# A change to a kernel

A Trainium2 kernel in raw Bass. Each change is traced through the code before it is run; then its result is given, and at the end why.

## The inputs

From the reference program:

~~~python
D_MODEL = 2048
BATCH = 1
SEQ = 256
DEPTH = 2
N_MIXERS = 2
N_META = 16
BLOCK = 128
WINDOW = 128
A_HEAD_DIM = 64
A_Q_HEADS = D_MODEL // A_HEAD_DIM
A_KV_HEADS = A_Q_HEADS // 8
A_GROUP = A_Q_HEADS // A_KV_HEADS
A_WIDTH = A_Q_HEADS * A_HEAD_DIM
A_KV_WIDTH = A_KV_HEADS * A_HEAD_DIM
A_IN = 2 * A_WIDTH + 2 * A_KV_WIDTH
B_HEAD_DIM = 128
B_HEADS = D_MODEL // B_HEAD_DIM
B_WIDTH = B_HEADS * B_HEAD_DIM
B_IN = 4 * B_WIDTH
B_PAD = BLOCK - N_META
N_BUCKETS = 32
MAX_DISTANCE = 128
N_A_LAYERS = (DEPTH + 1) // 2
N_B_LAYERS = DEPTH // 2
DEEPNORM_ALPHA = (2.0 * DEPTH) ** 0.25
DEEPNORM_BETA = (8.0 * DEPTH) ** -0.25
LN_EPS = 1e-5
NEG = -1e30
kernel_name = "hybrid_swa_sink_stickbreak_deepnorm"
_drawn_inputs = setup_inputs
def setup_inputs(seed: int = 0) -> dict:
    key = jax.random.key(seed)
    ks = jax.random.split(key, 10)
    f32 = jnp.float32
    nrm = jax.random.normal
    x = nrm(ks[0], (BATCH, SEQ, D_MODEL), f32)
    meta_tokens = nrm(ks[1], (N_META, D_MODEL), f32)
    rel_bias = 0.5 * nrm(ks[2], (N_BUCKETS, A_Q_HEADS), f32)
    w_in_a = nrm(ks[3], (N_A_LAYERS, D_MODEL, A_IN), f32) * D_MODEL ** -0.5
    sinks_a = 0.5 * nrm(ks[4], (N_A_LAYERS, A_Q_HEADS), f32)
    w_out_a = nrm(ks[5], (N_A_LAYERS, A_WIDTH, D_MODEL), f32) * (A_WIDTH ** -0.5 * DEEPNORM_BETA)
    w_in_b = nrm(ks[6], (N_B_LAYERS, D_MODEL, B_IN), f32) * D_MODEL ** -0.5
    w_out_b = nrm(ks[7], (N_B_LAYERS, B_WIDTH, D_MODEL), f32) * (B_WIDTH ** -0.5 * DEEPNORM_BETA)
    ln_g = 1.0 + 0.02 * nrm(ks[8], (DEPTH, D_MODEL), f32)
    ln_b = 0.02 * nrm(ks[9], (DEPTH, D_MODEL), f32)
    return {"x": x, "meta_tokens": meta_tokens, "rel_bias": rel_bias,
            "w_in_a": w_in_a, "sinks_a": sinks_a, "w_out_a": w_out_a,
            "w_in_b": w_in_b, "w_out_b": w_out_b, "ln_g": ln_g, "ln_b": ln_b}
def setup_inputs(seed=0):
    import zlib
    import numpy as np
    out = dict(_drawn_inputs(seed))
    spreads = {}
    factors = {'rel_bias': 3.276, 'sinks_a': 35.307}
    for name, (base, spread) in spreads.items():
        noise = np.random.default_rng([zlib.crc32(name.encode()), seed]).standard_normal(out[name].shape)
        drawn = base * np.exp(spread * noise) if base else spread * noise
        out[name] = __import__('jax').numpy.asarray(drawn.astype(out[name].dtype))
    for name, factor in factors.items():
        out[name] = (out[name] * factor).astype(out[name].dtype)
    return out
~~~

## The kernel

This version passes the check below. Parts that the changes do not touch are left out, as marked.

~~~python
import numpy as np
import concourse.bass as bass
from concourse import mybir
from contextlib import ExitStack
D = 2048
META = 16
SEQ = 256
T = META + SEQ
BLK = 128
KT = D // 128
HALF = KT // 2
CW = 256
ALPHA = (2.0 * 2) ** 0.25
EPS = 1e-5
NEG = -1e30
A_HD = 64
A_SCALE = A_HD ** -0.5
B_SCALE = 128 ** -0.5
N_BUCKETS = 32
LOC = 384
# ... lines 21 to 27 stand in the diff
P_K, P_V, P_Q0 = 0, 1, 2
A_ITERS = 8
P_OUT_A = P_Q0 + 2 * A_ITERS
P_B = P_OUT_A + D // CW
B_ITERS = 8
P_OUT_B = P_B + 4 * B_ITERS
N_PAIRS = P_OUT_B + D // CW
N_CHUNKS = 2 * N_PAIRS
RAW_SLOTS = 2
# ... lines 37 to 39 left out
def trunk(nc, xT, chunks, rel_bias, sinks, onehot, tab_mask, consts, ln_cols, ln_rows, table, out):
    f32, f32r = mybir.dt.float32, mybir.dt.float32r
    ALU, ACT, AX = mybir.AluOpType, mybir.ActivationFunctionType, mybir.AxisListType
    with ExitStack() as ctx:
        def sb(name, shape, dt=f32):
            return ctx.enter_context(nc.sbuf_tensor(name, shape, dt))
        def sem(name):
            return ctx.enter_context(nc.semaphore(name))
        raw = sb("raw", [128, RAW_SLOTS, HALF, CW])
        w_hi = sb("w_hi", [128, SPLIT_SLOTS, HALF, CW], f32r)
        w_lo = sb("w_lo", [128, SPLIT_SLOTS, HALF, CW], f32r)
        h = sb("h", [128, KT, T])
        x_hi = sb("x_hi", [128, KT, T], f32r)
        x_lo = sb("x_lo", [128, KT, T], f32r)
        og_hi = sb("og_hi", [128, KT, T], f32r)
        og_lo = sb("og_lo", [128, KT, T], f32r)
        ident = sb("ident", [128, 128])
        ident_r = sb("ident_r", [128, 128], f32r)
        mask_r = sb("mask_r", [128, 256 + 2 * META], f32r)
        neg_upper_r = sb("neg_upper_r", [128, 128], f32r)
# ... lines 60 to 67 stand in the diff
        small = sb("small", [128, 7, 12])
        row_max, neg_max, sink_exp, row_sum, denom, rinv, sink_shift = (small[:, n, :] for n in range(7))
        bn_out = mean_w[:, 0:96].rearrange("p (a b c) -> p a b c", b=D // CW, c=6)
        bn_mv = mean_w[:, 96:104].rearrange("p (a b) -> p a b", b=4)
        work = sb("work", [128, WORK])
        def carve(sizes):
            at, views = 0, {}
            for name, shape in sizes:
                n = int(np.prod(shape))
                v = work[:, at:at + n]
                if len(shape) == 2:
                    v = v.rearrange("p (a b) -> p a b", b=shape[1])
                if len(shape) == 3:
                    v = v.rearrange("p (a b c) -> p a b c", b=shape[1], c=shape[2])
                views[name] = v
                at += n
            assert at <= WORK, (at, WORK)
            return views
        a = carve([("q", (2, T)), ("gate", (2, T)), ("og", (T,)), ("kT", (2, T)), ("V", (2, 256)), ("VL", (256,)),
                   ("V_cur", (2, 128)), ("VL_cur", (128,)), ("bias", (4, SW)), ("t", (4, SW)),
                   ("pt", (2, SW)), ("neg_sink", (A_ITERS * 12,))])
        neg_sink = a["neg_sink"]
        setup = carve([("skip", (2 * HALF * CW,)), ("onehot", (TAB,)), ("mask", (TAB,)), ("rel", (N_BUCKETS,)),
# ... lines 91 to 104 stand in the diff
        v_acc_0 = (bank[4], bank[7])
        spin_bank = bank[7]
        raw_loaded = [sem(f"raw_loaded{s}") for s in range(RAW_SLOTS)]
        hi_ready, lo_ready, half_used = sem("hi_ready"), sem("lo_ready"), sem("half_used")
        tile_full = [sem("tile_full0"), sem("tile_full1")]
        tile_free = [sem("tile_free0"), sem("tile_free1")]
        x_loaded = [sem(f"x_loaded{n}") for n in range(5)]
        kv_loaded = [sem(f"kv_loaded{n}") for n in range(9)]
        kv_hi, kv_lo = sem("kv_hi"), sem("kv_lo")
# ... lines 114 to 123 left out
        pt_ready, pt_copied, pv_done = sem("pt_ready"), sem("pt_copied"), sem("pv_done")
        gate_exp, o_read, og_hi_ready, og_lo_ready = (sem("gate_exp"), sem("o_read"), sem("og_hi_ready"),
# ... lines 126 to 130 left out
        z_ready, sp_abs, sp_exp, sp_ln = sem("z_ready"), sem("sp_abs"), sem("sp_exp"), sem("sp_ln")
        sp_ready, sp_hi_ready, sp_lo_ready = sem("sp_ready"), sem("sp_hi_ready"), sem("sp_lo_ready")
        tail_ready, vtb_ready, vb_copied = sem("tail_ready"), sem("vtb_ready"), sem("vb_copied")
# ... lines 134 to 156 left out
        def _(sp):
            def load(n, slot):
                sp.dma_start(raw[:, slot, :, :].rearrange("p t c -> p (t c)"), chunks[n]) \
                  .then_inc(raw_loaded[slot], 16)
            for n, cut in enumerate(X_PARTS):
                if n >= X_EARLY:
                    sp.dma_start(h[:, slice(*cut), :], xT[:, slice(*cut), :]).then_inc(x_loaded[n], 16)
                for m in KV_ORDER[n]:
# ... lines 165 to 172 left out
                    sp.dma_start(dst, src).then_inc(kv_loaded[m], 16)
            for s in range(RAW_SLOTS):
                sp.wait_ge(kv_lo, (3, 5)[s])
                load(2 * RAW_SLOTS + s, s)
            with sp.Fori(3, N_CHUNKS // RAW_SLOTS) as r:
                for s in range(RAW_SLOTS):
                    sp.wait_ge(lo_ready, RAW_SLOTS * (r - 1) + s - 3)
                    load(RAW_SLOTS * r + s, s)
            for j in range(2):
                for c in range(4):
                    sp.wait_ge(out_ready, 4 * j + c + 1)
                    sp.dma_start(out[j * 128:(j + 1) * 128, c * 512:(c + 1) * 512],
                                 f["r"][:, j, c * 512:(c + 1) * 512]).then_inc(stored, 16)
            sp.wait_ge(stored, 16 * 8)
        @block.tensor
        def _(pe):
            mm = nc.tensor.matmul
            def project(P, m_hi, m_lo, cols, x_from=None, between=None, token_major=False, late=None,
                        banks=None, free_at=None):
                for half in range(2):
# ... lines 193 to 195 left out
                    for u, k in order:
# ... lines 197 to 199 left out
                        if kt == 0 and not banks:
                            pe.wait_ge(tile_free[u], P if free_at is None else free_at)
# ... lines 202 to 204 left out
                        part = slice(u * 128, u * 128 + 128)
# ... lines 206 to 213 left out
                        for n, (l, r) in enumerate(terms):
                            last = mm(o, l, r, start=(kt == 0 and n == 0), stop=(kt == KT - 1 and n == 2))
                        if half == 0 and (u, k) == order[-1]:
                            last.then_inc(half_used, 1)
                        if kt == KT - 1:
                            last.then_inc(tile_full[u], 1)
                    if half == 0 and between:
                        between()
            ALL, SEQ_COLS = slice(0, T), slice(META, T)
            zeros = small.rearrange("p a b -> p (a b)")
            pe.wait_ge(sink_ready, 1)
            for _ in range(SPINS_0):
                mm(o_a[0:84, 0:84], zeros, zeros, start=True, stop=True)
            def first_terms(chunk, u, k):
                kt = k + HALF * (chunk // 2)
                o = (acc, v_acc)[chunk % 2][u][:, 0:T]
                whi, wlo = (w[:, chunk, k, u * 128:u * 128 + 128] for w in (w_hi, w_lo))
                mm(o, whi, x_hi[:, kt, :], start=(kt == 0), stop=False)
                mm(o, whi, x_lo[:, kt, :], start=False, stop=False)
                return mm(o, wlo, x_hi[:, kt, :], start=False, stop=(kt == KT - 1))
# ... lines 234 to 236 left out
            for k in range(HALF):
# ... lines 238 to 240 left out
                for chunk in range(2):
                    for u in range(2):
                        last = first_terms(chunk, u, k)
            last.then_inc(half_used, 1)
            for k in range(HALF):
# ... lines 246 to 248 left out
                for u in range(2):
                    last = first_terms(2, u, k)
                    if k == HALF - 1:
                        last.then_inc(tile_full[u], 1)
            for u in range(2):
                for k in range(HALF):
                    if u == 0 and k % 4 == 0:
                        pe.wait_ge(kv_lo, len(KV_PARTS) + 3 + k // 4)
                    last = first_terms(3, u, k)
                    if (u, k) == (0, 0):
                        last.then_inc(half_used, 1)
                last.then_inc(tile_full[u], 1)
            def table():
                pe.wait_ge(setup_loaded, 16 * 5)
                mm(tab_bank[0:32, 0:LOC], setup["rel"][0:32, :], setup["onehot"][0:32, 0:LOC],
                   start=True, stop=True)
                mm(o_a[0:32, 0:T], setup["rel"][0:32, :], setup["onehot"][0:32, LOC:TAB],
# ... lines 266 to 271 left out
            def turn_value_a(u):
                pe.wait_ge(tile_free[u], P_V + 1)
                vT = a["gate"][:, u, :]
                nc.tensor.transpose(pt_bank[u][:, 0:128], vT[:, 0:128], ident[:])
                nc.tensor.transpose(pt_bank[u][:, 128:256], vT[:, 128:256], ident[:])
                nc.tensor.transpose(pt_bank[u][0:16, 256:384], vT[:, 256:272], ident[:]).then_inc(vt_ready, 1)
            project(P_Q0, x_hi, x_lo, ALL, between=values_a, late=table, free_at=P_K + 1)
            def scores_of(i, u):
# ... lines 280 to 284 left out
                for rows, (lo, n), q_cut in ((128, (0, 272), slice(0, 128)), (128, (272, 144), slice(128, 256)),
                                             (16, (416, 16), slice(256, 272))):
                    for step, (q, k) in enumerate(((q_hi, k_hi_cur), (q_hi, k_lo_cur), (q_lo, k_hi_cur))):
                        for h2 in range(2):
                            part = slice(64 * h2, 64 * h2 + 64)
                            m = mm(scores[h2][0:rows, lo:lo + n], q[part, u, q_cut], k[part, 0:n],
# ... lines 291 to 293 left out
            def turn_a(i, pair):
                n = 2 * i + pair
                for b in range(2):
# ... lines 297 to 301 left out
                    nc.tensor.transpose(x[:, 0:128], t[:, 0:128], ident[:])
                    nc.tensor.transpose(x[:, 128:PT_M], t[:, 272:400], ident[:])
                    nc.tensor.transpose(x[:, PT_K1:PT_T], t[:, 128:256], ident[:])
                for b in range(2):
                    x, t = pt_bank[b], a["t"][:, 2 * pair + b, :]
                    mm(x[0:16, PT_M:PT_K1], t[:, 416:432], ident[:, 0:16], start=True, stop=True)
                    mm(x[0:16, PT_T:PT_K2], t[:, 400:416], ident[:, 0:16], start=True, stop=True)
                    mm(x[0:16, PT_K2:SW], t[:, 256:272], ident[:, 0:16], start=True, stop=True).then_inc(pt_ready, 1)
            def value_a(i, pair):
# ... lines 311 to 313 left out
                if not (isinstance(n, int) and n == 0):
                    pe.wait_ge(o_read, n)
                pe.wait_ge(pt_copied, 2 * (n + 1))
                for step in range(3):
                    for b in range(2):
                        cols = slice(64 * b, 64 * b + 64)
# ... lines 320 to 323 left out
                        m = mm(o[:, 0:n], l, r, start=(step == 0), stop=(step == 2))
                        if step == 2:
                            m.then_inc(pv_done, 1)
            project(P_Q0 + 1, x_hi, x_lo, ALL, between=lambda: scores_of(0, 0),
                    late=lambda: scores_of(0, 1))
            def body_a(i, last):
# ... lines 330 to 346 left out
            def shift_mean():
                pe.wait_ge(pair_sum, 1)
                mm(bank[2][:, 0:T], mean_w[:], ln["pair"], start=True, stop=True).then_inc(mean_ready, 1)
# ... lines 350 to 354 left out
            def means():
                pe.wait_ge(c_summed, KT - 2)
                pe.wait_ge(sq_summed, KT - 2)
                mm(bank[2][:, 0:T], mean_w[:], ln["c_sum"], start=True, stop=False)
                mm(bank[3][:, 0:T], mean_w[:], ln["sq_sum"], start=True, stop=False)
            project(P_B - 1, og_hi, og_lo, ALL, late=means)
            for u in range(2):
                pe.wait_ge(tile_free[u], P_B)
                m = mm(bank[2][:, 0:T], mean_w[:], h[:, KT - 2 + u, :], start=False, stop=(u == 1))
            m.then_inc(mean_ready, 1)
            for u in range(2):
                pe.wait_ge(sq_ready, KT - 1 + u)
                m = mm(bank[3][:, 0:T], mean_w[:], ln["sq"][:, u, :], start=False, stop=(u == 1))
            m.then_inc(mean_ready, 1)
            pe.wait_ge(consts_ready, 4)
            pe.wait_ge(o_read, O_A)
            for _ in range(SPINS):
                mm(spin_bank[:, 0:256], ident_r[:], mask_r[:, 0:256], start=True, stop=True)
# ... lines 373 to 417 stand in the diff
                        kt = half * HALF + k
                        for pair in range(2):
                            P = P_B + pair
                            slot = 2 * half_slot(P) + half
                            if k == 0:
                                pe.wait_ge(lo_ready, 2 * P + half - 3)
                            if kt == 0:
                                for u in range(2):
                                    pe.wait_ge(*((tile_free[u], P_B), (pt_copied, PT_A))[pair])
# ... lines 427 to 430 left out
                            for u in range(2):
# ... lines 432 to 435 left out
                                mm(o, whi, xh, start=(kt == 0), stop=False)
                                mm(o, whi, xl, start=False, stop=False)
                                last = mm(o, wlo, xh, start=False, stop=(kt == KT - 1))
                                if kt == KT - 1:
                                    last.then_inc(tile_full[u], 1)
                            if kt == HALF - 1:
                                last.then_inc(half_used, 1)
# ... lines 443 to 459 left out
            def residual_rows():
                pe.wait_ge(h_offset, KT)
                pe.wait_ge(o_read, O_A + KT)
                pe.wait_ge(pt_copied, PT_A + 2 * B_ITERS)
                for n in range(8):
# ... lines 465 to 467 left out
                    for q in range(4):
                        m = nc.tensor.transpose(bank[2 + n % 6][:, q * 128:(q + 1) * 128],
                                                h[:, 4 * tg + q, META + 128 * j:META + 128 * (j + 1)], ident[:])
# ... lines 471 to 478 left out
            for u in range(2):
                for P in (N_PAIRS - 2, N_PAIRS - 1):
                    for kt in range(KT):
# ... lines 482 to 484 left out
                        part = slice(u * 128, u * 128 + 128)
                        terms = ((og_hi, w_hi), (og_lo, w_hi), (og_hi, w_lo))
                        for n, (m, w) in enumerate(terms):
                            last = mm(last_acc[u][P % 2][:, 0:CW], m[:, kt, part], w[:, slot, k, :],
                                      start=(kt == 0 and n == 0), stop=(kt == KT - 1 and n == 2))
                    last.then_inc(last_full, 1)
# ... lines 491 to 493 left out
        def _(act):
            A = nc.scalar.activation
            for n, cut in enumerate(X_PARTS[:X_EARLY]):
                act.dma_start(h[:, slice(*cut), :], xT[:, slice(*cut), :]).then_inc(x_loaded[n], 16)
            nc.scalar.preload_act_table_set("exp_and_others")
            def split_hi(P, half):
# ... lines 500 to 502 left out
                A(w_hi[:, slot, :, :], raw[:, half, :, :], ACT.Copy).then_inc(hi_ready, 1)
            def evac(P, u, dst, cols, scale=1.0):
                act.wait_ge(tile_full[u], P + 1)
                src = v_acc if isinstance(P, int) and P == P_V else acc
                A(dst, src[u][:, cols], ACT.Copy, scale=scale).then_inc(tile_free[u], 1)
            def x_part(n):
                act.wait_ge(x_loaded[n], 16)
                cut = slice(*X_PARTS[n])
                A(x_hi[:, cut, :], h[:, cut, :], ACT.Copy).then_inc(x_hi_ready, 1)
            def guess_rstd(y, v, ready, at, done):
                act.wait_ge(ready, at)
                A(y, v, ACT.Ln).then_inc(rs_guess, 1)
                act.wait_ge(rs_guess, done + 1)
                A(y, y, ACT.Exp, scale=-0.5).then_inc(rs_guess, 1)
            def kv_part_hi(n):
                act.wait_ge(kv_loaded[n], 16)
                r, h_part, _ = kv_views(n)
                A(h_part, r, ACT.Copy).then_inc(kv_hi, 1)
# ... lines 521 to 525 left out
            for u in range(2):
                evac(P_K, u, a["kT"][:, u, :], slice(0, T))
            split_hi(2, 1)
            for u in range(2):
                evac(P_V, u, a["gate"][:, u, :], slice(0, T))
# ... lines 531 to 533 left out
            for dst, lo, n in ((ident_r, 0, 128), (mask_r, 128, 256 + 2 * META), (neg_upper_r, 512, 128),
                               (neg_ones_r, 640, 128)):
                A(dst[:], flat[:, lo:lo + n], ACT.Copy).then_inc(consts_ready, 1)
            for u in range(2):
                act.wait_ge(vt_ready, u + 1)
                A(a["V"][:, :, u * 128:(u + 1) * 128],
                  pt_bank[u][:, 0:256].rearrange("p (a b) -> p a b", b=128), ACT.Copy).then_inc(v_copied, 1)
                A(a["VL"][0:16, u * 128:(u + 1) * 128], pt_bank[u][0:16, 256:384], ACT.Copy).then_inc(v_copied, 1)
            split_hi(3, 1)
            def queries(P, i):
                if not (isinstance(i, int) and i == 0):
                    act.wait_ge(q_lo_ready, i)
                for u in range(2):
                    evac(P, u, backwards(a["q"][:, u, :]), slice(0, T), A_SCALE)
            def queries_hi(i):
                act.wait_ge(tile_free[1], P_Q0 + 1 if isinstance(i, int) and i == 0 else P_Q0 + 2 * i)
                A(q_hi, a["q"], ACT.Copy).then_inc(q_hi_ready, 1)
# ... lines 551 to 554 left out
            def exps(i):
                act.wait_ge(shift_step, 2 * (i + 1))
                for c in range(4):
                    for s, (lo, n, rows) in enumerate(((0, 272, 128), (272, 144, 128), (416, 16, 16))):
                        col = 4 * s + c
                        t = a["t"][0:rows, c, lo:lo + n]
                        A(t, t, ACT.Exp, bias=neg_max[0:rows, col:col + 1],
                          accum_out=row_sum[0:rows, col:col + 1]).then_inc(probs_exp, 1)
                A(sink_exp, sink_shift, ACT.Exp).then_inc(probs_exp, 1)
            def copies(i, pair):
                n = 2 * i + pair
                if not (isinstance(n, int) and n == 0):
                    act.wait_ge(pv_done, 2 * n)
                for b in range(2):
                    act.wait_ge(pt_ready, 2 * n + b + 1)
                    A(a["pt"][:, b, :], pt_bank[b][:, 0:SW], ACT.Copy).then_inc(pt_copied, 1)
            def gate_tanh(P, i):
                for u in range(2):
                    act.wait_ge(tile_full[u], P + 1)
                    if not (isinstance(i, int) and i == 0):
                        act.wait_ge(o_read, 2 * i)
                    A(a["gate"][:, u, :], acc[u][:, 0:T], ACT.Tanh, scale=0.5).then_inc(gate_exp, 1)
            def gated_hi(i, pair):
                act.wait_ge(o_read, 2 * i + pair + 1)
                A(og_hi[:, 2 * i + pair, :], a["og"], ACT.Copy).then_inc(og_hi_ready, 1)
# ... lines 580 to 584 left out
            def body_a(i, last):
# ... lines 586 to 593 left out
                if not last:
                    split_hi(Pg + 3, 0)
                gated_hi(i - 1, 1)
                if last:
# ... lines 598 to 602 left out
                if not last:
# ... lines 604 to 612 left out
            def square(t, u, ready, count):
# ... lines 614 to 616 left out
                A(ln["sq"][:, u, :], h[:, t + u, :], ACT.Square).then_inc(sq_ready, 1)
# ... lines 618 to 620 left out
            A(ln["shift"], bank[2][:, 0:T], ACT.Copy, scale=float(D // CW)).then_inc(shift_ready, 1)
            for u in range(2):
                square(0, u, c_ready, u + 1)
            with act.Fori(0, 3) as j:
                for p in range(2):
                    P = P_OUT_A + 1 + 2 * j + p
                    split_hi(P + 2, 0)
                    for u in range(2):
                        square(2 + 4 * j + 2 * p, u, tile_free[u], P + 1)
                    split_hi(P + 2, 1)
            split_hi(P_B + 1, 0)
            for u in range(2):
                square(KT - 2, u, tile_free[u], P_B)
            act.wait_ge(mean_ready, 2)
            A(ln["mu"], bank[2][:, 0:T], ACT.Copy).then_inc(mu_copied, 1)
            guess_rstd(ln["rstd"], ln["var"], ln_step, 4, 0)
            split_hi(P_B + 1, 1)
            for t in range(2 * LN_SINGLE):
                act.wait_ge(normed, t + 1)
                A(x_hi[:, t, :], h[:, t, :], ACT.Identity, bias=ln_gb[:, 1, t:t + 1]).then_inc(x_hi_ready, 1)
            def scaled(n):
                act.wait_ge(normed, n + LN_SINGLE + 1)
                for t in (2 * n, 2 * n + 1):
                    g, b = ln_gb[:, 0, t:t + 1], ln_gb[:, 1, t:t + 1]
                    A(x_hi[:, t, :], h[:, t, :], ACT.Identity, scale=g, bias=b).then_inc(x_hi_ready, 1)
                    A(h[:, t, :], h[:, t, :], ACT.Identity, scale=g, bias=b).then_inc(h_offset, 1)
# ... lines 647 to 650 left out
            for t in range(2 * LN_SINGLE):
                act.wait_ge(x_lo_ready, X_A + t + 1)
                A(h[:, t, :], h[:, t, :], ACT.Identity, bias=ln_gb[:, 1, t:t + 1]).then_inc(h_offset, 1)
            def body_b(i):
                P = P_B + 4 * i
                k_acc = k_acc_0 if isinstance(i, int) else acc
                if not isinstance(i, int):
                    split_hi(P + 2, 0)
                for u in range(2):
                    evac(P, u, b["q"][:, u, :], slice(0, SEQ), B_SCALE)
                if not isinstance(i, int):
                    split_hi(P + 2, 1)
# ... lines 663 to 676 stand in the diff
                    A(w, z, ACT.Abs).then_inc(sp_abs, 1)
                for n, (z, w) in enumerate(parts):
                    act.wait_ge(sp_abs, 2 * i + n + 1)
                    A(w, w, ACT.Exp, scale=-1.0).then_inc(sp_exp, 1)
                for n, (z, w) in enumerate(parts):
                    act.wait_ge(sp_exp, 2 * i + n + 1)
# ... lines 683 to 689 stand in the diff
                else:
                    split_hi(P + 4, 1)
                    split_hi(P + 5, 0)
                for n, (z, w) in enumerate(parts):
# ... lines 694 to 701 stand in the diff
                for u in range(2):
                    act.wait_ge(tile_full[u], P + 3 + 1)
                    A(b["gate"][:, u, :], acc[u][:, 0:SEQ], ACT.Exp, scale=-1.0).then_inc(gateb_exp, 1)
                split_hi(P + 5, 1)
                for u in range(2):
                    act.wait_ge(o_read, O_A + 2 * i + u + 1)
                    A(og_hi[:, 2 * i + u, 0:SEQ], b["og"], ACT.Copy).then_inc(og_hi_ready, 1)
            body_b(0)
# ... lines 710 to 712 left out
            act.dma_start(f["gb"], ln_rows.to_broadcast([128, 2, D])).then_inc(rows_loaded, 16)
            for n in range(8):
                j, tg = n // 4, n % 4
                act.wait_ge(ht_ready, n + 1)
                A(f["r"][:, j, tg * 512:(tg + 1) * 512], bank[2 + n % 6][:], ACT.Copy, scale=ALPHA) \
# ... lines 718 to 725 left out
        def _(dve):
# ... lines 727 to 733 left out
            def x_rest(n):
                cut = slice(*X_PARTS[n])
# ... lines 736 to 756 left out
            V.tensor_tensor(setup["tab"][0:32, 0:LOC], tab_bank[0:32, 0:LOC], setup["mask"][0:32, 0:LOC],
                            ALU.add).then_inc(tab_ready, 1)
            V.tensor_tensor(setup["tab"][0:32, LOC:TAB], o_a[0:32, 0:T], setup["mask"][0:32, LOC:TAB],
                            ALU.add).then_inc(tab_ready, 1)
            V.tensor_scalar(neg_sink, setup["sink"], -1.0, None, ALU.mult).then_inc(sink_ready, 1)
# ... lines 762 to 770 left out
            def row_maxima(i):
                dve.wait_ge(bias_loaded, 80 * (i + 1))
                for c in range(4):
# ... lines 774 to 776 left out
                    V.tensor_tensor(a["t"][:, c, 0:416], scores[c % 2][:, 0:416], a["bias"][:, c, 0:416],
                                    ALU.add).then_inc(scores_read, 1)
                    V.tensor_tensor(a["t"][0:16, c, 416:432], scores[c % 2][0:16, 416:432],
                                    a["bias"][0:16, c, 416:432], ALU.add).then_inc(scores_read, 1)
                dve.wait_ge(scores_read, 8 * (i + 1))
                for s, (lo, n, rows) in enumerate(BLOCKS):
# ... lines 783 to 786 left out
                V.scalar_tensor_tensor(neg_max, row_max, -1.0, sink, ALU.mult, ALU.min).then_inc(shift_step, 1)
                dve.wait_ge(shift_step, 2 * i + 1)
                V.tensor_tensor(sink_shift, neg_max, sink, ALU.subtract).then_inc(shift_step, 1)
            def normalise(i):
                dve.wait_ge(probs_exp, 13 * (i + 1))
                V.tensor_tensor(denom, row_sum, sink_exp, ALU.add).then_inc(norm_step, 1)
# ... lines 793 to 795 left out
                for c in range(4):
                    for s, (lo, n, rows) in enumerate(BLOCKS):
                        col = 4 * s + c
                        t = a["t"][0:rows, c, lo:lo + n]
                        V.tensor_scalar(t, t, rinv[0:rows, col:col + 1], None, ALU.mult).then_inc(probs_ready, 1)
            def gates(P, i):
                for u in range(2):
                    dve.wait_ge(gate_exp, 2 * i + u + 1)
                    g = a["gate"][:, u, :]
                    V.scalar_tensor_tensor(g, g, 1.0, acc[u][:, 0:T], ALU.add, ALU.mult).then_inc(tile_free[u], 1)
            def gated(P, i, pair):
                dve.wait_ge(pv_done, 4 * i + 2 * pair + 2)
                dve.wait_ge(tile_free[pair], P + 1)
                if pair or not (isinstance(i, int) and i == 0):
                    dve.wait_ge(og_lo_ready, 2 * i + pair)
                V.scalar_tensor_tensor(a["og"], backwards(o_a[:, 0:T]), 0.5, a["gate"][:, pair, :],
                                       ALU.mult, ALU.mult).then_inc(o_read, 1)
            def gated_lo(i, pair):
                t = 2 * i + pair
                dve.wait_ge(o_read, t + 1)
                dve.wait_ge(og_hi_ready, t + 1)
                V.tensor_tensor(og_lo[:, t, :], a["og"], og_hi[:, t, :].bitcast(f32),
# ... lines 818 to 827 left out
            def body_a(i, last):
# ... lines 829 to 837 left out
                if last:
# ... lines 839 to 845 left out
                if not last:
# ... lines 847 to 854 left out
            def residual(P, u, t):
                dve.wait_ge(tile_full[u], P + 1)
                V.scalar_tensor_tensor(h[:, t, :], h[:, t, :], ALPHA, acc[u][:, 0:T], ALU.mult, ALU.add) \
                 .then_inc(tile_free[u], 1)
                dve.wait_ge(tile_free[u], P + 1)
            def shifted(t):
                V.tensor_tensor(h[:, t, :], h[:, t, :], ln["shift"], ALU.subtract).then_inc(c_ready, 1)
                dve.wait_ge(c_ready, t + 1)
                V.tensor_tensor(ln["c_sum"], ln["c_sum"], h[:, t, :], ALU.add).then_inc(c_summed, 1)
                dve.wait_ge(c_summed, t + 1)
            def squared(t, u):
                dve.wait_ge(sq_ready, t + 1)
                V.tensor_tensor(ln["sq_sum"], ln["sq_sum"], ln["sq"][:, u, :], ALU.add).then_inc(sq_summed, 1)
                dve.wait_ge(sq_summed, t + 1)
            def prepared(t):
                V.scalar_tensor_tensor(h[:, t, :], h[:, t, :], ALPHA, ln["shift"], ALU.mult, ALU.subtract) \
                 .then_inc(prepared_rows, 1)
            def combined(P, u, t):
                dve.wait_ge(tile_full[u], P + 1)
                dve.wait_ge(prepared_rows, t - 1)
                V.tensor_tensor(h[:, t, :], h[:, t, :], acc[u][:, 0:T], ALU.add).then_inc(tile_free[u], 1)
            def out_a(P, t):
                for u in range(2):
# ... lines 878 to 880 left out
                    dve.wait_ge(tile_free[u], P + 1)
                    V.tensor_tensor(ln["c_sum"], ln["c_sum"], h[:, t + u, :], ALU.add).then_inc(c_summed, 1)
# ... lines 883 to 892 left out
            V.tensor_tensor(ln["pair"], h[:, 0, :], h[:, 1, :], ALU.add).then_inc(pair_sum, 1)
# ... lines 894 to 908 left out
            def newton(y, v, tmp, step, at):
                V.tensor_tensor(tmp, v, y, ALU.mult).then_inc(step, 1)
                dve.wait_ge(step, at + 1)
                V.scalar_tensor_tensor(tmp, tmp, -0.5, y, ALU.mult, ALU.mult).then_inc(step, 1)
                dve.wait_ge(step, at + 2)
                V.scalar_tensor_tensor(y, tmp, 1.5, y, ALU.add, ALU.mult).then_inc(step, 1)
                dve.wait_ge(step, at + 3)
            dve.wait_ge(mu_copied, 1)
            V.tensor_tensor(ln["mu2"], ln["mu"], ln["mu"], ALU.mult).then_inc(ln_step, 1)
            dve.wait_ge(ln_step, 3)
            dve.wait_ge(mean_ready, 3)
            V.scalar_tensor_tensor(ln["var"], bank[3][:, 0:T], EPS, ln["mu2"], ALU.add, ALU.subtract) \
             .then_inc(ln_step, 1)
            def on_pair(row):
                return row.rearrange("p (a t) -> p a t", a=1).to_broadcast([128, 2, T])
# ... lines 924 to 926 left out
            def single(n):
                dve.wait_ge(rows_centred, n + 1)
                for t in (2 * n, 2 * n + 1):
                    V.scalar_tensor_tensor(h[:, t, :], h[:, t, :], ln_gb[:, 0, t:t + 1], ln["rstd"],
                                           ALU.mult, ALU.mult).then_inc(normed, 1)
                for t in (2 * n, 2 * n + 1):
                    dve.wait_ge(x_hi_ready, X_A + t + 1)
                    V.scalar_tensor_tensor(x_lo[:, t, :], h[:, t, :], ln_gb[:, 1, t:t + 1],
                                           x_hi[:, t, :].bitcast(f32), ALU.add, ALU.subtract).then_inc(x_lo_ready, 1)
            def scale_rows(n):
                hh = h[:, 2 * n:2 * n + 2, :]
                dve.wait_ge(rows_centred, n + 1)
                V.tensor_tensor(hh, hh, on_pair(ln["rstd"]), ALU.mult).then_inc(normed, 1)
            def rest(n):
                two = slice(2 * n, 2 * n + 2)
# ... lines 942 to 945 left out
            def split_lo_quarter(P, half, n):
                slot, cut = 2 * half_slot(P) + half, slice(2 * n, 2 * n + 2)
# ... lines 948 to 972 left out
                rest(n)
                if n == LN_SINGLE:
                    split_lo_quarter(P_B + 1, 1, 2)
                    split_lo_quarter(P_B + 1, 1, 3)
                if n == KT // 2 - 2:
                    split_lo(P_B + 2, 0)
            def body_b(i):
                P = P_B + 4 * i
# ... lines 981 to 999 stand in the diff
                split_lo(P + 4, 1)
                split_lo(P + 5, 0)
                for u in range(2):
                    dve.wait_ge(gateb_exp, 2 * i + u + 1)
                    V.tensor_scalar(b["gate"][:, u, :], b["gate"][:, u, :], 1.0, None, ALU.add) \
                     .then_inc(gateb_den, 1)
                    dve.wait_ge(gateb_den, 4 * i + 2 * u + 1)
                    V.reciprocal(b["gate"][:, u, :], b["gate"][:, u, :]).then_inc(gateb_den, 1)
                    dve.wait_ge(gateb_den, 4 * i + 2 * u + 2)
                    V.tensor_tensor(b["gate"][:, u, :], acc[u][:, 0:SEQ], b["gate"][:, u, :], ALU.mult) \
                     .then_inc(tile_free[u], 1)
                split_lo(P + 5, 1)
                for u in range(2):
# ... lines 1013 to 1019 stand in the diff
                                    ALU.subtract).then_inc(og_lo_ready, 1)
            body_b(0)
            with dve.Fori(1, B_ITERS) as i:
                body_b(i)
            dve.wait_ge(r_ready, 8)
            def out_cols(u, P):
                r = f["r"][:, u, bass.ds(CW * (P - P_OUT_B), CW)]
                dve.wait_ge(tile_full[u], P + 1)
                V.tensor_tensor(r, acc[u][:, 0:CW], r, ALU.add).then_inc(tile_free[u], 1)
                dve.wait_ge(tile_free[u], P + 1)
# ... lines 1030 to 1037 left out
            def last_cols(u):
                for n, P in enumerate((N_PAIRS - 2, N_PAIRS - 1)):
                    r = f["r"][:, u, CW * (P - P_OUT_B):CW * (P - P_OUT_B + 1)]
                    dve.wait_ge(last_full, 2 * u + n + 1)
                    V.tensor_tensor(r, last_acc[u][P % 2][:, 0:CW], r, ALU.add).then_inc(last_rows, 1)
                    dve.wait_ge(last_rows, 2 * u + n + 1)
                    V.bn_stats(bn_out[:, u, P - P_OUT_B, :], r).then_inc(summed, 1)
            def token_rstd(u):
# ... lines 1046 to 1049 left out
                V.tensor_scalar(var, var, EPS, None, ALU.add).then_inc(fin_step, 1)
# ... lines 1051 to 1054 left out
            def normalise_tokens(u, cs):
                def step(c, second):
                    cut = slice(c * 512, (c + 1) * 512)
                    r = f["r"][:, u, cut]
                    if not second:
                        V.scalar_tensor_tensor(r, r, bn_mv[:, u, 0:1], f["gb"][:, 0, cut],
                                               ALU.subtract, ALU.mult).then_inc(centred, 1)
                    else:
                        dve.wait_ge(centred, 4 * u + c + 1)
                        V.scalar_tensor_tensor(r, r, bn_mv[:, u, 2:3], f["gb"][:, 1, cut],
                                               ALU.mult, ALU.add).then_inc(out_ready, 1)
# ... lines 1066 to 1080 left out
        def _(pool):
# ... lines 1082 to 1086 left out
            pool.dma_start(setup["sink"], sinks.to_broadcast([128, A_ITERS * 12])).then_inc(setup_loaded, 16)
            pool.dma_start(ident[:], consts[:, 0, :]).then_inc(consts_loaded, 16)
# ... lines 1089 to 1093 left out
            def stage(i, first):
                ax = i // 4
                if first:
                    pool.wait_ge(tile_free[0], P_K + 1)
                    pool.wait_ge(tile_free[1], P_K + 1)
                else:
                    pool.wait_ge(scores_ready, 4 * i)
                pool.tensor_copy(k_hi_cur, a["kT"][:, ax, :]).then_inc(k_staged, 1)
# ... lines 1102 to 1113 left out
                pool.tensor_tensor(k_lo_cur, a["kT"][:, ax, :], k_hi_cur.bitcast(f32), ALU.subtract) \
# ... lines 1115 to 1118 left out
                else:
                    pool.wait_ge(pv_done, 4 * i)
# ... lines 1121 to 1130 left out
def both(ap, apart):
    (p, n), (step, count) = ap.ap
    return bass.AP(ap.tensor, ap.offset, [[p, n], [apart, 2], [step, count]])
# ... lines 1134 to 1139 left out
def t5_bucket(d):
    d = np.maximum(d, 0)
    large = 16 + (np.log(np.maximum(d, 1).astype(np.float32) / 16) / np.log(128 / 16) * 16).astype(np.int32)
    return np.where(d < 16, d, np.minimum(large, N_BUCKETS - 1))
def kernel(**inputs):
# ... lines 1145 to 1147 left out
    x = np.asarray(inputs["x"])[0]
    meta = np.asarray(inputs["meta_tokens"])
    rel = np.asarray(inputs["rel_bias"])
    w_a = np.asarray(inputs["w_in_a"])[0]
    sinks = np.asarray(inputs["sinks_a"])[0]
    w_oa = np.asarray(inputs["w_out_a"])[0]
    w_b = np.asarray(inputs["w_in_b"])[0]
    w_ob = np.asarray(inputs["w_out_b"])[0]
    g, bb = np.asarray(inputs["ln_g"]), np.asarray(inputs["ln_b"])
    heads = [(2 * (i // 4) + b) * 8 + 2 * (i % 4) + u for i in range(8) for u in range(2) for b in range(2)]
    feats = np.concatenate([np.arange(64 * hd, 64 * hd + 64) for hd in heads])
# ... lines 1159 to 1167 left out
    cols += [w_ob[:, i * CW:(i + 1) * CW] for i in range(8)]
    halves = [c.reshape(2, HALF, 128, CW).transpose(0, 2, 1, 3) for c in cols]
    kv = np.stack([halves[0], halves[1]], 3)
    halves[0:2] = [kv[0].reshape(128, 2, HALF * CW).transpose(1, 0, 2).reshape(2, 128, HALF, CW),
                   np.stack([halves[0][1], halves[1][1]])]
    chunks = np.stack(halves).reshape(N_CHUNKS, 128, HALF * CW)
    d_loc, d_all = 255 - np.arange(LOC), T - 1 - np.arange(T)
    dist = np.concatenate([d_loc, d_all])
    onehot = (t5_bucket(dist)[None, :] == np.arange(N_BUCKETS)[:, None]).astype(np.float32)
# ... lines 1177 to 1183 stand in the diff
    arrays = {
        "xT": np.concatenate([meta, x], 0).T.reshape(KT, 128, T).transpose(1, 0, 2),
        "chunks": chunks,
        "rel_bias": rel[:, heads],
        "sinks": np.concatenate([np.tile(sinks[heads[4 * i:4 * i + 4]], 3) for i in range(8)])[None, :],
        "onehot": onehot,
        "tab_mask": tab_mask,
        "consts": consts,
        "ln_cols": np.stack([g[0].reshape(KT, 128).T, bb[0].reshape(KT, 128).T], 1),
        "ln_rows": np.stack([g[1], bb[1]])[None],
    }
    arrays = {k: np.ascontiguousarray(v) for k, v in arrays.items()}
# ... lines 1196 to 1198 left out
    out = nc.dram_tensor("out", (SEQ, D), f32, kind="ExternalOutput").ap()
# ... lines 1200 to 1202 left out
    return r.results[0]["out"].reshape(1, SEQ, D)
~~~

## The check

Each version is built for the chip and then run in the instruction-level simulator with its race detector on. The run must end, and the outputs must be finite and agree with the reference within bounds. A version can fail by a data race, a semaphore race, a deadlock, NaN or inf, wrong values, a read of memory that it has not written, or a refusal by the build. The simulator fills memory that was never written with NaN and refuses most reads of bytes that still belong to an earlier tile.

## Change 1, to the kernel above

~~~diff
--- before.py
+++ after.py
@@ -21,7 +21,12 @@
 TAB = LOC + T
 SW = 272 + 144 + 16
 PT_M, PT_K1, PT_T, PT_K2 = 256, 272, 400, 416
-B_K1, B_K2, B_Z = 256, 400, 416
+B_K1, B_K2, B_L = 256, 400, 2 * META
+B_HEADS = (slice(0, B_K2), slice(B_K2, 2 * B_K2 + B_L))
+B_LAST = slice(2 * B_K2, 2 * B_K2 + B_L)
+B_Z2 = 2 * B_K2 + B_L
+B_KEYS = (slice(0, SEQ), slice(T + META, 2 * T))
+B_ENDS = slice(T - 64, T + 64)
 B_Q1, B_Q2 = BLK - META, SEQ - META
 SPINS = 38
 LN_SINGLE = 3
@@ -60,8 +65,8 @@
         neg_ones_r = sb("neg_ones_r", [128, 128], f32r)
         mean_w = sb("mean_w", [128, 128])
         ln_gb = sb("ln_gb", [128, 2, KT])
-        parts_r = sb("parts_r", [128, 4, B_Z], f32r)
-        sp_hi, sp_lo = parts_r[:, 0:2, :], parts_r[:, 2:4, :]
+        parts_r = sb("parts_r", [128, 2, B_Z2], f32r)
+        sp_hi, sp_lo = parts_r[:, 0, :], parts_r[:, 1, :]
         flat_r = parts_r.rearrange("p a b -> p (a b)")
         q_hi, q_lo = (flat_r[:, n * T * 2:(n + 1) * T * 2].rearrange("p (a b) -> p a b", b=T) for n in range(2))
         k_hi_cur, k_lo_cur = og_hi[:, KT - 1, :], og_lo[:, KT - 1, :]
@@ -91,14 +96,14 @@
                        ("consts", (6, 128)), ("tab", (TAB,)), ("sink", (A_ITERS * 12,))])
         ln = carve([("skip", (3400,)), ("shift", (T,)), ("pair", (T,)), ("c_sum", (T,)), ("sq_sum", (T,)),
                     ("sq", (2, T)), ("mu", (T,)), ("mu2", (T,)), ("rstd", (T,)), ("var", (T,))])
-        b = carve([("q", (2, SEQ)), ("kT", (2, T)), ("vT", (2, T)), ("V", (2, 384)),
-                   ("w", (2, B_Z)), ("sp", (2, B_Z)), ("gate", (2, SEQ)), ("og", (SEQ,))])
+        b = carve([("q", (2, SEQ)), ("kT", (2 * T,)), ("vT", (2 * T,)), ("V", (2, 256)), ("V_last", (128,)),
+                   ("w", (B_Z2,)), ("sp", (B_Z2,)), ("gate", (2, SEQ)), ("og", (SEQ,))])
         f = carve([("r", (2, D)), ("gb", (2, D))])
         bank = [ctx.enter_context(nc.psum_tensor(f"bank{n}", [128, 512], f32)) for n in range(8)]
         acc = bank[0:2]
         scores = bank[2:4]
         pt_bank, tab_bank, o_a = bank[4:6], bank[6], bank[7]
-        z_bank, o_b = bank[2:4], bank[5:7]
+        z_bank, o_b, v_turned = bank[2:4], bank[5].rearrange("p (a b) -> p a b", b=SEQ), bank[6]
         last_acc = (bank[2:4], bank[4:6])
         k_acc_0 = bank[5:7]
         v_acc = bank[2:4]
@@ -373,45 +378,52 @@
             def scores_b(i):
                 for u in range(2):
                     pe.wait_ge(tile_free[u], P_B + 4 * i + 2)
-                    z, q, k = z_bank[u], b["q"][:, u, :], b["kT"][:, u, :]
+                    z, q, k = z_bank[u], b["q"][:, u, :], b["kT"][:, B_KEYS[u]]
                     if u == 0:
                         pe.wait_ge(pt_copied, PT_A + 2 * i)
                     mm(z[:, 0:B_K1], k[:, 0:128], q, start=True, stop=False)
                     mm(z[:, B_K1:B_K2], k[:, 128:256], q[:, B_Q1:SEQ], start=False, stop=False)
-                    mm(z[:, B_K2:B_Z], k[:, T - 128:T], q[:, B_Q2:SEQ], start=False, stop=False)
-                    mm(z[:, 0:B_Q1], ident_r[:], mask_r[:, 0:B_Q1], start=False, stop=False)
-                    mm(z[:, B_K1:B_Z], ident_r[:], mask_r[:, 128:128 + B_Z - B_K1], start=False, stop=True) \
-                        .then_inc(z_ready, 1)
+                    m = mm(both(z[:, 0:128], B_K1), ident_r[:], mask_r[:, 0:256].rearrange("p (a b) -> p a b", b=128),
+                           start=False, stop=(u == 0))
+                    if u == 0:
+                        m.then_inc(z_ready, 1)
+                z = z_bank[1][:, B_K2:B_K2 + B_L]
+                mm(z, b["kT"][:, B_ENDS], b["q"][:, :, B_Q2:SEQ], start=False, stop=False)
+                mm(z, ident_r[:], mask_r[:, 256:256 + B_L], start=False, stop=True).then_inc(z_ready, 1)
             def tails(i):
                 add = dict(start=False, stop=True, skip_group_check=True)
                 for u in range(2):
                     pe.wait_ge(sp_lo_ready, 2 * i + u + 1)
-                    z, parts = z_bank[u], (sp_hi[:, u, :], sp_lo[:, u, :])
+                    z, parts = z_bank[u], (sp_hi[:, B_HEADS[u]], sp_lo[:, B_HEADS[u]])
                     for s in parts:
-                        mm(z[:, 0:B_Z], neg_upper_r[:], s, **add)
+                        mm(z[:, 0:B_HEADS[u].stop - B_HEADS[u].start], neg_upper_r[:], s, **add)
                     for s in parts:
                         mm(z[:, B_Q1:SEQ], neg_ones_r[:], s[:, B_K1:B_K2], **add)
-                        last_keys = s[:, B_K2:B_Z].rearrange("p (a c) -> p a c", a=1).to_broadcast([128, 2, META])
-                        m = mm(both(z[:, B_Q2:SEQ], B_K2 - META - B_Q2), neg_ones_r[:], last_keys, **add)
+                    if u == 0:
+                        pe.wait_ge(sp_lo_ready, 2 * i + 2)
+                    for s in (sp_hi, sp_lo):
+                        last = s[:, B_LAST.start + META * u:B_LAST.start + META * (u + 1)]
+                        last = last.rearrange("p (a c) -> p a c", a=1).to_broadcast([128, 2, META])
+                        m = mm(both(z[:, B_Q2:SEQ], B_K2 - META - B_Q2), neg_ones_r[:], last, **add)
                     m.then_inc(tail_ready, 1)
             def turn_values(i):
                 for u in range(2):
                     pe.wait_ge(tile_free[u], P_B + 4 * i + 3)
                     if u == 0:
                         pe.wait_ge(o_read, O_A + 2 * i)
-                    v, o = b["vT"][:, u, :], o_b[u]
+                    v, o = b["vT"][:, B_KEYS[u]], v_turned[:, 256 * u:256 * u + 256]
                     nc.tensor.transpose(o[:, 0:128], v[:, 0:128], ident[:])
-                    nc.tensor.transpose(o[:, 128:256], v[:, 128:256], ident[:])
-                    nc.tensor.transpose(o[:, 256:384], v[:, T - 128:T], ident[:]).then_inc(vtb_ready, 1)
+                    nc.tensor.transpose(o[:, 128:256], v[:, 128:256], ident[:]).then_inc(vtb_ready, 1)
+                nc.tensor.transpose(bank[5][:, 0:128], b["vT"][:, B_ENDS], ident[:]).then_inc(vtb_ready, 1)
             def attend_b(i):
                 pe.wait_ge(pt_copied, PT_A + 2 * (i + 1))
-                pe.wait_ge(vb_copied, 2 * (i + 1))
-                for u in range(2):
-                    o, w, v = o_b[u], b["w"][:, u, :], b["V"][:, u, :]
-                    mm(o[:, 0:SEQ], v[:, 0:128], w[:, 0:B_K1], start=True, stop=False)
+                pe.wait_ge(vb_copied, 3 * (i + 1))
+                for u in range(2):
+                    o, w, v = o_b[:, u, :], b["w"][:, B_HEADS[u]], b["V"][:, u, :]
+                    mm(o, v[:, 0:128], w[:, 0:B_K1], start=True, stop=False)
                     mm(o[:, B_Q1:SEQ], v[:, 128:256], w[:, B_K1:B_K2], start=False, stop=False)
-                    mm(o[:, B_Q2:SEQ], v[:, 256:384], w[:, B_K2:B_Z], start=False, stop=True) \
-                        .then_inc(pv_done, 1)
+                last = b["w"][:, B_LAST].rearrange("p (a c) -> p a c", c=META)
+                mm(o_b[:, :, B_Q2:SEQ], b["V_last"], last, start=False, stop=True).then_inc(pv_done, 2)
             def queries_and_keys_0():
                 for half in range(2):
                     for k in range(HALF):
@@ -663,14 +675,17 @@
                     split_hi(P + 3, 0)
                 for u in range(2):
                     act.wait_ge(tile_full[u], P + 2)
-                    A(b["kT"][:, u, :], k_acc[u][:, 0:T], ACT.Copy).then_inc(tile_free[u], 1)
+                    if u:
+                        A(b["kT"][:, T:T + META], k_acc[u][:, SEQ:T], ACT.Copy)
+                    A(b["kT"][:, B_KEYS[u]] if u else b["kT"][:, 0:T], k_acc[u][:, 0:SEQ if u else T], ACT.Copy) \
+                        .then_inc(tile_free[u], 1)
                 if isinstance(i, int):
                     split_hi(P + 2, 1)
                     split_hi(P + 3, 0)
                 if not isinstance(i, int):
                     split_hi(P + 3, 1)
                     split_hi(P + 4, 0)
-                parts = [(z_bank[u][:, 0:B_Z], b["w"][:, u, :]) for u in range(2)]
+                parts = [(z_bank[u][:, 0:c.stop - c.start], b["w"][:, c]) for u, c in enumerate(B_HEADS)]
                 act.wait_ge(pv_done, PV_A + 2 * i)
                 for n, (z, w) in enumerate(parts):
                     act.wait_ge(z_ready, 2 * i + n + 1)
@@ -683,7 +698,7 @@
                     A(w, w, ACT.Ln, bias=1.0).then_inc(sp_ln, 1)
                 for u in range(2):
                     act.wait_ge(sp_ready, 2 * i + u + 1)
-                    A(sp_hi[:, u, :], b["sp"][:, u, :], ACT.Copy).then_inc(sp_hi_ready, 1)
+                    A(sp_hi[:, B_HEADS[u]], b["sp"][:, B_HEADS[u]], ACT.Copy).then_inc(sp_hi_ready, 1)
                 if isinstance(i, int):
                     split_hi(P + 3, 1)
                     split_hi(P + 4, 0)
@@ -694,8 +709,10 @@
                     act.wait_ge(tail_ready, 2 * i + n + 1)
                     A(w, z, ACT.Exp).then_inc(pt_copied, 1)
                 for u in range(2):
-                    act.wait_ge(vtb_ready, 2 * i + u + 1)
-                    A(b["V"][:, u, :], o_b[u][:, 0:384], ACT.Copy).then_inc(vb_copied, 1)
+                    act.wait_ge(vtb_ready, 3 * i + u + 1)
+                    A(b["V"][:, u, :], v_turned[:, 256 * u:256 * u + 256], ACT.Copy).then_inc(vb_copied, 1)
+                act.wait_ge(vtb_ready, 3 * i + 3)
+                A(b["V_last"], bank[5][:, 0:128], ACT.Copy).then_inc(vb_copied, 1)
                 if isinstance(i, int):
                     split_hi(P + 4, 1)
                     split_hi(P + 5, 0)
@@ -981,19 +998,22 @@
                 ahead = ((3, 1), (4, 0))
                 for p, half in ((2, 1), (3, 0)) if isinstance(i, int) else ((2, 0), (2, 1), (3, 0)) + ahead:
                     split_lo(P + p, half)
-                parts = [(z_bank[u][:, 0:B_Z], b["w"][:, u, :], b["sp"][:, u, :]) for u in range(2)]
+                parts = [(z_bank[u][:, 0:c.stop - c.start], b["w"][:, c], b["sp"][:, c]) for u, c in enumerate(B_HEADS)]
                 dve.wait_ge(pt_copied, PT_A + 2 * i)
                 for n, (z, w, s) in enumerate(parts):
                     dve.wait_ge(sp_ln, 2 * i + n + 1)
                     V.scalar_tensor_tensor(s, z, 0.0, w, ALU.max, ALU.add).then_inc(sp_ready, 1)
                 for u in range(2):
                     dve.wait_ge(sp_hi_ready, 2 * i + u + 1)
-                    V.tensor_tensor(sp_lo[:, u, :], b["sp"][:, u, :], sp_hi[:, u, :].bitcast(f32),
+                    V.tensor_tensor(sp_lo[:, B_HEADS[u]], b["sp"][:, B_HEADS[u]], sp_hi[:, B_HEADS[u]].bitcast(f32),
                                     ALU.subtract).then_inc(sp_lo_ready, 1)
                 v_acc = v_acc_0 if isinstance(i, int) else acc
                 for u in range(2):
                     dve.wait_ge(tile_full[u], P + 3)
-                    V.tensor_copy(b["vT"][:, u, :], v_acc[u][:, 0:T]).then_inc(tile_free[u], 1)
+                    if u:
+                        V.tensor_copy(b["vT"][:, T:T + META], v_acc[u][:, SEQ:T])
+                    V.tensor_copy(b["vT"][:, B_KEYS[u]] if u else b["vT"][:, 0:T], v_acc[u][:, 0:SEQ if u else T]) \
+                        .then_inc(tile_free[u], 1)
                 if isinstance(i, int):
                     for p, half in ahead:
                         split_lo(P + p, half)
@@ -1013,7 +1033,7 @@
                     dve.wait_ge(pv_done, PV_A + 2 * i + u + 1)
                     dve.wait_ge(tile_free[u], P + 4)
                     dve.wait_ge(og_lo_ready, O_A + 2 * i + u)
-                    V.tensor_tensor(b["og"], o_b[u][:, 0:SEQ], b["gate"][:, u, :], ALU.mult).then_inc(o_read, 1)
+                    V.tensor_tensor(b["og"], o_b[:, u, :], b["gate"][:, u, :], ALU.mult).then_inc(o_read, 1)
                     dve.wait_ge(o_read, O_A + 2 * i + u + 1)
                     dve.wait_ge(og_hi_ready, O_A + 2 * i + u + 1)
                     V.tensor_tensor(og_lo[:, 2 * i + u, 0:SEQ], b["og"], og_hi[:, 2 * i + u, 0:SEQ].bitcast(f32),
@@ -1177,7 +1197,8 @@
     tab_mask = np.zeros((32, TAB), np.float32)
     tab_mask[:, :LOC] = np.where((d_loc >= 0) & (d_loc < BLK), 0.0, NEG)[None, :]
     p, c = np.arange(128)[:, None], np.arange(128)[None, :]
-    last_keys = np.where((c >= META) & (c < 2 * META) & ((p < B_Q1) | (p >= B_Q1 + c - META)), NEG, 0.0)
+    first_last = np.where(c < META, 64 - META, 64)
+    last_keys = np.where((c < B_L) & ((p < first_last) | (p >= first_last + c % META)), NEG, 0.0)
     consts = np.stack([p == c, np.where(p >= c + META, NEG, 0.0), np.where(p >= c, NEG, 0.0), last_keys,
                        np.where(p >= c, -1.0, 0.0), np.full((128, 128), -1.0),
                        np.full((128, 128), 1.0 / D)], 1).astype(np.float32)
~~~

### Trace

1. Hunks in the diff's order.
 - Constants: `B_Z` goes; `B_HEADS` = (0:400, 400:832), `B_LAST` = 800:832, `B_Z2` = 832, `B_KEYS` = (0:256, 288:544), `B_ENDS` = 208:336.
 - `parts_r` becomes [128, 2, 832]; `sp_hi`, `sp_lo` become flat.
 - `b` carve: flat `kT`, `vT`, `w`, `sp`; `V` of (2, 256); new `V_last`. Banks: `o_b` becomes bank 5 split in two halves of 256, `v_turned` is bank 6.
 - PE: `scores_b`, `tails`, `turn_values`, `attend_b` (banks 2, 3, 5, 6; `z_ready`, `tail_ready`, `vtb_ready`, `pv_done`).
 - ACT: `kT` evacuation in two pieces for u=1, `parts`, `sp_hi`, three copies of V with `vtb_ready` and `vb_copied` at 3 per trip.
 - DVE: `parts`, `sp_lo`, `vT` evacuation in two pieces, the `og` read.
 - Host: `last_keys` has new rows and columns.

2. Space. `parts_r` was 4·416 = 1664 elements and is 2·832 = 1664. The `q_hi`/`q_lo` views need 4·272 = 1088, so they fit. The `b` carve totals 512+544+544+512+128+832+832+512+256 = 4672, against 4800 before. No growth.

3. Is the `kT` layout right? Head 0 writes 0:272, tokens 0..271. Head 1 writes `b["kT"][:, T:T + META]` = 272:288 from `k_acc[1][:, SEQ:T]`, tokens 256..271, and 288:544 from columns 0:256. `B_ENDS` = 208:336 therefore holds head 0's last keys in rows 48..63 and head 1's in rows 64..79. All 544 columns are written before use. The short Copy has no increment, but the next ACT instruction carries `tile_free[1]`; the Trainium skill calls ScalarE's and VectorE's queues strict FIFO but does not spell out this completion case. Nothing printed shows these two pieces reaching the reader out of order. The `vT` pair on DVE has the same form and neither second piece reads the first.

4. Does the mask match? `first_last` is 48 for c<16 and 64 after; column c keeps rows from there up to `first_last + c % 16`, exclusive. Column 0 keeps none, column 15 keeps 48..62, column 16 none, column 31 keeps 64..78. The old mask kept rows 112 to 112+c−17 for c in 16..31, the same strict triangle. The cross-head products, such as head 0 queries against head 1 keys, all get NEG. Closed by `(p < first_last) | (p >= first_last + c % META)`.

5. The joined mask matmul: `both(z[:, 0:128], B_K1)` reaches columns 0:128 and 256:384 with mask columns 0:128 and 128:256. Columns 112..127 of the first block have `p >= c + META` false everywhere, so zero is added. Columns 384:400 lose only a zero mask. The pattern ends at 383, inside the 512-element bank. Values match.

6. Are the written-bits of bank 3 sound in `scores_b`? For u=1 the first matmul has `start=True`, clearing the bank; columns 256:400 and then 400:432 are first written with `start=False` and overwrite, and the masks accumulate. One start per bank. The final `z_ready` comes after everything in bank 3. The element counts of `z` (32) and `b["q"][:, :, B_Q2:SEQ]` (2·16) agree. Sound.

7. `tails`: head 0 spans 400 columns, head 1 432. Head u's last columns are 800+16u, width 16. For u=0 those lie in part 1, and `pe.wait_ge(sp_lo_ready, 2 * i + 2)` precedes that read; part 1's `sp_hi` is covered since `sp_lo` is computed from it. Rows of the other head have z = NEG, where max(z,0) + ln(1+exp(−|z|)) = 0, so sums over 128 rows pick up only the right head. Each head's exp reads its own bank 2 or 3 after its `tail_ready`. Fine.

8. `turn_values`: u=0 writes bank 6 columns 0:256 and raises `vtb_ready` to 3i+1; u=1 then writes columns 256:512 of the same bank. ACT's first copy waits only `act.wait_ge(vtb_ready, 3 * i + u + 1)` and reads columns 0:256. Could ACT read bank 6 while PE transposes the second head there? The Trainium skill's PSUM page says a TensorE write and a ScalarE read of one bank and quadrant collide even on disjoint columns. Before the change these were banks 5 and 6. ACT also passes `tail_ready` 2i+2 earlier in its queue; if PE issues `turn_values` ahead of `tails`, that wait orders the pair. The calls stand in PE's `body_b`, which is left out, so this is possible and not settled.

9. Counts. `vtb_ready` gains 1+1+1 per trip; ACT waits 1, 2, 3 at i=0 and 22, 23, 24 at i=7. `vb_copied` gains 3; PE waits 3 at i=0 and 24 at i=7. `pv_done` gains 2 by one matmul; DVE waits `PV_A + 2i + 1` and `+2`, both met after it, and ACT's next trip waits `PV_A + 2(i+1)`. The totals agree and no wait is starved. The language examples show compute increments of 1 as what "can" be used; nothing printed settles an amount of 2 as refused.

10. `attend_b`, bank 5, both heads in one 2 KiB bank, columns 0:256 and 256:512. Trip i=0:
 - u=0: `mm(o, v[:, 0:128], w[:, 0:B_K1], start=True, stop=False)` clears the bank's bits and writes columns 0:256, setting their bits. The second adds to columns 112:256.
 - u=1: the same line with `start=True` targets columns 256:512. Does it leave head 0's bits alone? The Trainium skill's PSUM page says `first_mm` clears bits over the whole 2 KiB bank on the quadrants written, not only the output's columns. All 128 partitions are written, so bits of columns 0:256 become clear, data intact. Its two matmuls set only 256:512.
 - Last: `mm(o_b[:, :, B_Q2:SEQ], b["V_last"], last, start=False, stop=True)` writes columns 240:256 and 496:512. On 496:512 the bits are set and it adds. On 240:256 the bits are clear and it overwrites.

11. Consequence. Head 0 of each pair loses the products over tokens 0..255 for sequence queries 240..255; only the keys among tokens 256..271 remain. For query 240 every row of its last column is masked, so its output becomes exactly zero. DVE then reads `o_b[:, u, :]` times the gate into `b["og"]`, which feeds the output projection. This repeats for i = 0..7, eight of sixteen heads, in the last 16 output rows. The values are finite, and for query 240 the loss is the whole stick-breaking sum, not rounding.

12. Does the simulator follow this whole-bank clearing? It keeps the written-bits of PSUM, and the passing code depends on it: `mm(z[:, B_K1:B_K2], ..., start=False, ...)` writes columns that its group's start does not name and expects an overwrite. The open group of u=0 when u=1 starts could also meet a group check, since `skip_group_check=True` exists in `tails`; what that check tests is not printed.

13. Remaining reads: `og` waits `pv_done`, after the last matmul, so bank 5 is not read mid-write. PE's write to bank 5 after the `V_last` copy is ordered by `vb_copied` 3(i+1). Those places hold.

14. Ranking. The second `start=True` in bank 5 corrupts head 0's last 16 queries on every schedule. The bank 6 overlap is possible only under the unseen order in PE's `body_b`; a group-check refusal is less supported still. The forecast is finite but wrong values, from accumulation lost in `attend_b`.

Verdict before the run: it gives wrong values (chance of passing: 5 in 100).

### Result

The version failed with a data race.

~~~text
PsumBankConflict: PSUM bank conflict (core 0): Activation READ(bank6) and the earlier PE WRITE(bank6) both use PSUM bank 6, partitions 0-31, and nothing orders them: the earlier instruction is PE instruction #3500 and engine Activation is only synchronized with PE instructions through #3498.
Prior Instruction I-2654 :  PE Matmult out=[dt.float32@bank6_set+384:[[512, 128], [1, 128]]] in=[dt.float32@ident_set:[[128, 128], [1, 128]], dt.float32@work_set+1472:[[8192, 128], [1, 128]]] start_tensor_calc=True stop_tensor_calc=True is_transpose=True tile_size=(128, 128) tile_position=(0, 0)  update:S[vtb_ready]++1
Current Instruction I-4402 : ACT Activation wait:S[vtb_ready]>=1 out=[dt.float32@work_set+1600:[[8192, 128], [1, 256]]] in=[dt.float32@bank6_set:[[512, 128], [1, 256]], 0, 1, 0] func=ActivationFunctionType.Copy  update:S[vb_copied]++1
~~~

## Trying a fix

Step 8 found it: ACT's I-4402 waits for `vtb_ready` 1 and reads bank 6, while I-2654, PE #3500, writes column 384; synchronisation reaches #3498. Both bank 6 copies need 3i+2. Step 10's second `start=True` in bank 5 needs mending too: only head 0 may start it.

~~~diff
--- before.py
+++ after.py
@@ -421,5 +421,5 @@
                 for u in range(2):
                     o, w, v = o_b[:, u, :], b["w"][:, B_HEADS[u]], b["V"][:, u, :]
-                    mm(o, v[:, 0:128], w[:, 0:B_K1], start=True, stop=False)
+                    mm(o, v[:, 0:128], w[:, 0:B_K1], start=(u == 0), stop=False)
                     mm(o[:, B_Q1:SEQ], v[:, 128:256], w[:, B_K1:B_K2], start=False, stop=False)
                 last = b["w"][:, B_LAST].rearrange("p (a c) -> p a c", c=META)
@@ -710,5 +710,5 @@
                     A(w, z, ACT.Exp).then_inc(pt_copied, 1)
                 for u in range(2):
-                    act.wait_ge(vtb_ready, 3 * i + u + 1)
+                    act.wait_ge(vtb_ready, 3 * i + 2)
                     A(b["V"][:, u, :], v_turned[:, 256 * u:256 * u + 256], ACT.Copy).then_inc(vb_copied, 1)
                 act.wait_ge(vtb_ready, 3 * i + 3)
~~~

Count 3i+2 follows every bank 6 transpose of the trip; the last transpose uses bank 5, so no wait is starved. With one start, head 1 overwrites columns whose bits are clear, and the joint matmul adds to both heads. Counts and space stay unchanged. The remaining risk is a fault behind the first one, such as the group check on the shared bank 5 or the two-piece `vT` write. Chance of passing: 87 in 100.

The patched version passed the check.

The run confirms that `vtb_ready` at 3i+2 before the first bank 6 copy removes the conflict, and that no later fault fails the check; the patched version was not run on a chip. It cures the race. It gives up the overlap of head 0's copy with head 1's transposes, which the shared bank does not allow. The `start=(u == 0)` hunk was not run alone, so its need rests on the bank-wide clearing rule.

## Why change 1 failed

A TensorE write and a ScalarE read conflict by bank and quadrant, not by column; the message and the Trainium skill's PSUM page agree. Before the change each head's turned values had their own bank, `o_b[u]` in `bank[5:7]`, so one signal per head was enough.

For bank 5 the same page gives the second rule: a start clears the bits of the whole bank on the quadrants written.

A chip would be harmed if the two overlapped in time: the page reports error 1004 and wrong read data. Not run on a chip.

The trace in hindsight. Step 8 found the exact pair and the right rule, then left it "possible and not settled" on the idea that `tail_ready` might order it. The step's condition was sound, but it was not met. For `tail_ready` to cover head 1's transposes, PE would have to issue them before `tails`, and the message shows that ACT's synchronization stopped short of them. Step 14 ranked the pair below a value error, although the printed increment between the heads does not itself cover the bank's second writer.

Steps 10 and 11 describe a second fault, the start for both heads in bank 5. It is supported by the PSUM page, and the patched version has `start=(u == 0)` instead; no run isolates it. A race is reported when the copy is reached, before any output is compared, and in a trip `attend_b` waits for `vb_copied`, so the copy comes first.

Step 6's remark on one start per bank stands.

To carry over. When a change packs two buffers into one PSUM bank, check that every PE write to the bank is ordered before or after each other engine's access to the same quadrants, even where the columns differ. Check also that no `start=True` falls in that bank and those quadrants while an earlier group there still has matmuls to add.
